# A change to a kernel

A Trainium2 kernel in Tile for eight cores. Each change is traced through the code before it is run; then its result is given, and at the end why.

## The inputs

From the reference program:

~~~python
D_MODEL = 1024
BATCH = 1
SEQ = 2048
DEPTH = 1
CTX_LEN = 256
GRID_W = 64
RET_HEADS = 4
RET_DK = 128
RET_DV = 128
RET_CHUNK = 128
RET_W = RET_HEADS * RET_DV
RET_SCALE = RET_DK ** -0.5
ATT_HEADS = 8
ATT_KV_HEADS = 2
ATT_GROUP = ATT_HEADS // ATT_KV_HEADS
ATT_HD = 64
ATT_W = ATT_HEADS * ATT_HD
ATT_SCALE = ATT_HD ** -0.5
Q_BLOCK = 128
MIX_W = RET_W + ATT_W
D_FF = 4 * D_MODEL
ROPE_BASE = 10000.0
EPS = 1e-6
RQ_OFF = 0
RK_OFF = RQ_OFF + RET_HEADS * RET_DK
RV_OFF = RK_OFF + RET_HEADS * RET_DK
RG_OFF = RV_OFF + RET_W
AQ_OFF = RG_OFF + RET_W
AK_OFF = AQ_OFF + ATT_W
AV_OFF = AK_OFF + ATT_KV_HEADS * ATT_HD
D_IN = AV_OFF + ATT_KV_HEADS * ATT_HD
SPLIT_IDX = [RK_OFF, RV_OFF, RG_OFF, AQ_OFF, AK_OFF, AV_OFF]
kernel_name = "hybrid_retention_gqa_dit_layer"
_drawn_inputs = setup_float32
def setup_float32(seed: int = 0) -> dict:
    key = jax.random.key(0)
    ks = jax.random.split(key, 17)
    f32 = jnp.float32
    nrm = lambda k, shape, s: jax.random.normal(k, shape, f32) * s
    base_rate = -(5.0 + jnp.arange(RET_HEADS, dtype=f32)) * np.float32(np.log(2.0))
    return {
        "x": nrm(ks[0], (BATCH, SEQ, D_MODEL), 1.0),
        "c": nrm(ks[1], (BATCH, D_MODEL), 1.0),
        "ctx": nrm(ks[2], (BATCH, CTX_LEN, D_MODEL), 1.0),
        "c_ctx": nrm(ks[3], (D_MODEL,), 1.0),
        "w_mod": nrm(ks[4], (DEPTH, D_MODEL, 6 * D_MODEL), 0.01),
        "b_mod": nrm(ks[5], (DEPTH, 6 * D_MODEL), 0.02),
        "norm1_g": 1.0 + nrm(ks[6], (DEPTH, D_MODEL), 0.02),
        "norm2_g": 1.0 + nrm(ks[7], (DEPTH, D_MODEL), 0.02),
        "w_in": nrm(ks[8], (DEPTH, D_MODEL, D_IN), D_MODEL ** -0.5),
        "w_out": nrm(ks[9], (DEPTH, MIX_W, D_MODEL), MIX_W ** -0.5),
        "ret_log_rate": base_rate[None, None, :] + nrm(ks[10], (DEPTH, 2, RET_HEADS), 0.05),
        "ret_gn_g": 1.0 + nrm(ks[11], (DEPTH, RET_W), 0.02),
        "q_norm_g": 1.0 + nrm(ks[12], (DEPTH, ATT_HD), 0.02),
        "k_norm_g": 1.0 + nrm(ks[13], (DEPTH, ATT_HD), 0.02),
        "w_ff1": nrm(ks[14], (DEPTH, D_MODEL, D_FF), D_MODEL ** -0.5),
        "w_ff2": nrm(ks[15], (DEPTH, D_FF, D_MODEL), D_FF ** -0.5),
        "final_norm_g": 1.0 + nrm(ks[16], (D_MODEL,), 0.02),
    }
def setup_float32(seed=0):
    import zlib
    import numpy as np
    out = dict(_drawn_inputs(seed))
    spreads = {}
    factors = {'ctx': 4.538,
     'c_ctx': 7.475,
     'norm1_g': 8.0,
     'norm2_g': 8.0,
     'ret_gn_g': 8.0,
     'q_norm_g': 8.0,
     'k_norm_g': 8.0,
     'final_norm_g': 2.86}
    for name, (base, spread) in spreads.items():
        noise = np.random.default_rng([zlib.crc32(name.encode()), seed]).standard_normal(out[name].shape)
        drawn = base * np.exp(spread * noise) if base else spread * noise
        out[name] = jnp.asarray(drawn.astype(out[name].dtype))
    for name, factor in factors.items():
        out[name] = (out[name] * factor).astype(out[name].dtype)
    return out
def setup_inputs():
    return {k: jnp.asarray(v).astype(jnp.bfloat16) for k, v in setup_float32(0).items()}
~~~

## The kernel

This version passes the check below. Parts that the changes do not touch are left out, as marked.

~~~python
import ml_dtypes
import numpy as np
import concourse.bass as bass
from concourse.libnrt import PhysicalAddress, get_dma_mask_from_physical, logical_to_physical_core_id
import concourse.tile as tile
from concourse import mybir
F = mybir.dt.float32
B = mybir.dt.bfloat16
AF = mybir.ActivationFunctionType
ALU = mybir.AluOpType
AX = mybir.AxisListType
GROUPS = [list(range(8))]
D = 1024
EPS = 1e-6
ALL = ("core_a", "core_b", "hbm")
RET_SCALE = 128 ** -0.5
ATT_SCALE = 64 ** -0.5
def bc(ap, dim, n):
    shape = list(ap.shape)
    shape[dim] = n
    return ap.broadcast_to(shape)
def input_shard_spec():
    return {
        "x": (None, ALL, None),
        "ctx": (None, ALL, None),
        "w_mod": (None, ALL, None),
        "c": (None, ALL),
        "c_ctx": (ALL,),
    }
def _tables():
    f32 = np.float32
    t = np.arange(2048, dtype=f32)
    def freqs(n):
        return (f32(10000.0) ** (-np.arange(n, dtype=f32) / f32(n))).astype(f32)
    ang = (t[:, None] * freqs(64)).astype(f32)
    row = np.repeat(np.arange(32, dtype=f32), 64)
    col = np.tile(np.arange(64, dtype=f32), 32)
# ... lines 38 to 58 left out
def kernel(tc, ins, outs):
# ... lines 60 to 66 left out
    ORDER = mybir.DependencyInfo(mybir.DependencyClass.NoSync, mybir.DependencyReason.DATA)
    SYNC = mybir.DependencyInfo(mybir.DependencyClass.Sync, mybir.DependencyReason.DATA)
    class InOrder:
        def __init__(self, eng):
            self.eng, self.on, self.last = eng, False, None
        def put(self, m):
            if self.on and self.last is not None:
                tc.add_manual_dep(m.ins, self.last.ins.name, ORDER, reason="order")
            self.last = m
            return m
        def __getattr__(self, name):
            f = getattr(self.eng, name)
            if name not in ORDERED:
                return f
            return lambda *a, **k: self.put(f(*a, **k))
    ORDERED = {"matmul", "transpose", "activation", "tensor_tensor", "tensor_scalar", "tensor_reduce", "tensor_copy",
               "scalar_tensor_tensor", "reciprocal", "bn_stats", "bn_aggr"}
    pe, act, vec, pool = InOrder(nc.tensor), InOrder(nc.scalar), InOrder(nc.vector), InOrder(nc.gpsimd)
# ... lines 85 to 87 left out
    sb = es.enter_context(tc.tile_pool(name="sb", bufs=1))
    ph = es.enter_context(tc.tile_pool(name="ph", bufs=1))
    ps = es.enter_context(tc.tile_pool(name="ps", bufs=1, space=bass.MemoryType.PSUM))
    dr = es.enter_context(tc.tile_pool(name="dr", bufs=1, space=bass.MemoryType.DRAM))
    def T(shape, dt, name, tag=None, bufs=1):
        return sb.tile(shape, dt, name=name, tag=tag or name, bufs=bufs)
    class Region:
        def __init__(self, pool, base):
            self.pool, self.top, self.at, self.turn = pool, base, {}, {}
        def __call__(self, shape, dt, name, tag=None, bufs=1, size=None):
            tag = tag or name
            if tag not in self.at:
                n = size or int(np.prod(shape[1:])) * (4 if dt == F else 2)
                n = (n + 31) // 32 * 32
                self.at[tag] = [self.top + i * n for i in range(bufs)]
                self.top += n * bufs
                self.turn[tag] = 0
            o = self.at[tag][self.turn[tag] % len(self.at[tag])]
            self.turn[tag] += 1
            return self.pool.tile(list(shape), dt, name=f"{name}_{self.turn[tag]}", tag=f"{tag}_{name}_{self.turn[tag]}", bufs=1, offset=o)
    EARLY_BYTES = 43232
    TE = Region(ph, 0)
    TA = Region(ph, EARLY_BYTES)
    def PA(dt=F, shape=(128, 2, 512)):
        return ps.tile(list(shape), dt, name="pa", tag="pa", bufs=2)
    def PB(dt=F, shape=(128, 512)):
        return ps.tile(list(shape), dt, name="pb", tag="pb", bufs=2)
    turn = {"n": 0, "both": True}
    def PC(dt=F, shape=(128, 512)):
        turn["n"] += 1
        tag = "po" if turn["both"] and turn["n"] % 2 else "pm"
        return ps.tile(list(shape), dt, name=tag, tag=tag, bufs=1)
    def PAh(dt=F, shape=(128, 512)):
        return PA(dt, shape)
    chain = []
    def bulk(dst, src, pace=True):
        d = sp.dma_start(out=dst, in_=src)
        if pace and len(chain) >= 3:
            tc.add_manual_dep(d.ins, chain[-3].ins.name, SYNC, reason="pace")
        chain.append(d)
    waiting, stepping = [], [False]
    def soon(f):
        if stepping[0]:
            waiting.append(f)
        else:
            f()
    cc_in = TE([128, 2], B, "cc_in")
    sp.dma_start(out=cc_in[:, 0:1], in_=ins["c"][:, :].rearrange("o p -> p o"))
    sp.dma_start(out=cc_in[:, 1:2], in_=ins["c_ctx"][:].unsqueeze(1))
    wm = [TE([128, 2048], B, f"wm{i}", tag="wm", bufs=2) for i in range(3)]
    bulk(wm[0][:], ins["w_mod"][0, :, 0:2048])
    x = T([128, 2, D], B, "x")
    for t in range(2):
        bulk(x[:, t, :], ins["x"][0, t * 128:(t + 1) * 128, :])
    cx = TE([32, D], B, "cx", tag="rb", size=4096)
    act.dma_start(out=cx[:], in_=ins["ctx"][0])
    rows = TE([64, 128], B, "rows")
    act.dma_start(out=rows[0:48, :], in_=ins["b_mod"][0].rearrange("(c p) -> c p", p=128))
    act.dma_start(out=rows[48:56, :], in_=ins["norm1_g"][0].rearrange("(c p) -> c p", p=128))
    act.dma_start(out=rows[56:64, :], in_=ins["norm2_g"][0].rearrange("(c p) -> c p", p=128))
    rate = T([128, 8], B, "rate")
    pool.dma_start(out=rate[:], in_=bc(ins["ret_log_rate"][:, :, :].rearrange("o d h -> o (d h)"), 0, 128))
    gk = TE([128, 64], B, "gk")
    pool.dma_start(out=gk[:], in_=bc(ins["k_norm_g"][:, :], 0, 128))
    gq = TE([128, 64], B, "gq")
    pool.dma_start(out=gq[:], in_=bc(ins["q_norm_g"][:, :], 0, 128))
    rope = TE([128, 2, 256], F, "rope")
    ctxpos = TE([128, 2], F, "ctxpos")
    rate_o = TE([128, 1], B, "rate_o")
# ... lines 157 to 167 left out
    def load_win(a, b):
        m = (a + b) // 2
        bulk(w_in[:, :, a:m], win_src[:, :, a:m])
        bulk(w_in[:, :, m:b], win_src[:, :, m:b])
    def later_loads(after):
        def small(eng_dma):
            tc.add_manual_dep(eng_dma.ins, after.ins.name, SYNC, reason="pace")
        n0 = len(chain)
# ... lines 176 to 193 left out
    ident = T([128, 128], B, "ident")
# ... lines 195 to 204 left out
    one = T([128, 1], F, "one")
    vec.memset(one[:], 1.0)
    scan_of = {}
    def scan_regs(e):
        epid = e.partition_id()
        way = e.snap(epid // 4, min_val=0, max_val=1)
        for i in range(8):
            scan_of[e, i] = e.snap(way * (7 - 2 * i) + i, min_val=min(i, 7 - i), max_val=max(i, 7 - i))
    scan_regs(pool)
    def rstd(dst, ss, scale):
        act.activation(dst, ss, AF.Ln, scale=scale, bias=eps[0:dst.shape[0], :])
        act.activation(dst, dst, AF.Exp, scale=-0.5)
    KA = [TA([128, 18, 128], B, f"ka{g}") for g in range(2)]
    QAs = [TA([128, 2, 128], B, f"QA{i}") for i in range(3)]
    warm = TA([128, 512], B, "warm", tag="gate0")
    vec.memset(warm[:], 0.0)
    wps = PA()[:, 0]
    def keep_warm(n, after=None):
        for i in range(n):
            m = pe.matmul(wps[:, 0:256], warm[:, 0:128], warm[:, 0:256], start=True, stop=True)
            if after is not None:
                tc.add_manual_dep(m.ins, after.ins.name, ORDER, reason="order")
    ce = TE([128, 2], F, "ce")
    act.activation(ce[:], cc_in[:], AF.Exp, scale=-1.0)
    vec.tensor_scalar(ce[:], ce[:], 1.0, 1e38, op0=ALU.add, op1=ALU.min)
    vec.reciprocal(ce[:], ce[:])
    cact = TE([128, 2], B, "cact")
    c_end = vec.tensor_tensor(cact[:], ce[:], cc_in[:], op=ALU.mult)
    keep_warm(20)
    m1 = PC()
    for ch in range(16):
        m1_end = pe.matmul(m1[:, 2 * ch:2 * ch + 2], wm[0][:, ch * 128:(ch + 1) * 128], cact[:], start=True, stop=True)
    mod1 = T([128, 32], F, "mod1")
    ev1 = vec.tensor_copy(mod1[:], m1[:, 0:32])
    mod1b = T([128, 9, 32], F, "mod1b", tag="mod1g")
    mod1g = mod1b[:, 0:8, :]
# ... lines 241 to 247 left out
    for t in range(2):
        act.activation(junk[:], x[:, t, :], AF.Square, accum_out=ssx[:, t:t + 1])
    cx2 = TE([32, D], F, "cx2", tag="q2", size=4096)
    m = vec.tensor_tensor(cx2[:], cx[:], cx[:], op=ALU.mult)
    tc.add_manual_dep(m.ins, c_end.ins.name, ORDER, reason="later")
    vec.tensor_reduce(ssx[0:32, 2:3], cx2[:], axis=AX.X, op=ALU.add)
    rs1 = T([128, 3], F, "rs1")
    rstd(rs1[:], ssx[:], 1.0 / D)
    xn = TE([128, 2, D], B, "xn", tag="ra")
    cxn = TE([32, D], B, "cxn", tag="q2", size=4096)
    for t in range(2):
        vec.tensor_scalar(xn[:, t, :], x[:, t, :], rs1[:, t:t + 1], None, op0=ALU.mult)
    vec.tensor_scalar(cxn[:], cx[:], rs1[0:32, 2:3], None, op0=ALU.mult)
    bt_ps = PC()
    pe.matmul(bt_ps[:, 0:64], rows[:], ident[0:64, 0:64], start=True, stop=True)
# ... lines 263 to 277 left out
    for ms in ([pool.memset(KA[g][64:128, :, :], 1.0) for g in range(2)] + [pool.memset(QAs[i][64:128], 0.0) for i in range(3)]):
        tc.add_manual_dep(ms.ins, m1r.ins.name, SYNC, reason="later")
# ... lines 280 to 291 left out
    def after_h(ins_, which):
        tc.add_manual_dep(ins_.ins, h_last[which].ins.name, ORDER, reason="later")
    rC, rS = rope[:, :, 0:128], rope[:, :, 128:256]
# ... lines 295 to 305 left out
        for hf in range(2):
            pool.tensor_tensor(sd[:, :, hf * 32:hf * 32 + 32], aS[:, :, hf * 32:hf * 32 + 32],
                               bc(g[:, 32 - hf * 32:64 - hf * 32].unsqueeze(1), 1, 2), op=ALU.mult)
    def proj(c0, n, dst_view):
        for t in range(2):
            for k in range(8):
                pe.matmul(dst_view(t), hT[:, k, t * 128:(t + 1) * 128], w_in[:, k, c0:c0 + n], start=(k == 0), stop=(k == 7))
    def proj_ctx(c0, n, dst):
        for k in range(8):
            pe.matmul(dst, hT[:, k, 256:288], w_in[:, k, c0:c0 + n], start=(k == 0), stop=(k == 7))
# ... lines 316 to 335 left out
    for hf in range(2):
# ... lines 337 to 356 left out
    kvg = TA([128, 8, 548], B, "kvg")
    vcg = TA([128, 2, 130], B, "vcg")
    with tc.collective(replica_groups=GROUPS, shared_outs=[kvg[:], vcg[:]], sems=2) as cc:
        i1 = cc.remote_dma_broadcast_einops(kvg[:], snd[:], remote_sem=cc.sems[0], repeat="R p f -> S p R f")
        i2 = cc.remote_dma_broadcast_einops(vcg[:], vcs[:], remote_sem=cc.sems[1], repeat="R (j p) c -> S (R p) j c", sizes=dict(j=2))
        cc.wait_inc(cc.sems[0], i1, acquire=[kvg[:]])
        cc.wait_inc(cc.sems[1], i2, acquire=[vcg[:]])
    lg = T([128, 8], F, "lg")
# ... lines 365 to 385 left out
    for h in range(4):
# ... lines 387 to 391 left out
        for jt in range(2):
            vec.tensor_tensor(Dm[:, h, jt * 384:jt * 384 + 128], e1[:], ident_s[:], op=ALU.add)
    aqp = PA()
    proj(2048, 512, lambda t: aqp[:, t, :])
    sqq = TE([128, 2, 512], F, "sqq", tag="ra")
    ssq = T([128, 2, 8], F, "ssq")
    rsq = T([128, 2, 8], F, "rsq")
    qa = [TA([128, 8, 65], B, f"qa{t}") for t in range(2)]
    qp = [TA([128, 4, 128], B, f"qp{t}") for t in range(2)]
    qf = [TE([128, 8, 64], F, f"qf{t}") for t in range(2)]
    qg = [TE([128, 8, 64], F, f"qg{t}") for t in range(2)]
    def q_rope(t, eng):
        act.activation(sqq[:, t], aqp[:, t], AF.Square)
        vec.tensor_reduce(ssq[:, t], sqq[:, t].rearrange("p (h d) -> p h d", h=8), axis=AX.X, op=ALU.add)
        rstd(rsq[:, t], ssq[:, t], 1.0 / 64)
        f, g = qf[t], qg[t]
        if eng is pool:
            act.activation(f[:].rearrange("p h d -> p (h d)"), aqp[:, t], AF.Copy)
            src = f[:]
        else:
            src = aqp[:, t].rearrange("p (h d) -> p h d", h=8)
        for hf in range(2):
            eng.tensor_tensor(g[:, :, hf * 32:hf * 32 + 32], src[:, :, 32 - hf * 32:64 - hf * 32],
                              bc(qS[:, t, hf * 32:hf * 32 + 32].unsqueeze(1), 1, 8), op=ALU.mult)
        eng.tensor_tensor(f[:], src, bc(qC[:, t].unsqueeze(1), 1, 8), op=ALU.mult)
        eng.tensor_tensor(f[:], f[:], g[:], op=ALU.add)
        eng.tensor_tensor(qa[t][:, :, 0:64], f[:], bc(rsq[:, t].unsqueeze(2), 2, 64), op=ALU.mult)
    qk_of = {}
    def q_sort(t):
        qk_of[t] = TE([128, 4, 2, 64], B, f"qk{t}")
        (vec if t == 0 else pool).tensor_copy(qk_of[t][:], qa[t][:, :, 0:64].rearrange("p (k i) d -> p i k d", k=2))
    def q_pairs(t):
        tp = PC(B, (128, 4, 128))
        qk = qk_of[t]
        for i in range(4):
            pe.transpose(tp[:, i, :], qk[:, i].rearrange("p k d -> p (k d)"), ident[:])
        soon(lambda: act.activation(qp[t][:], tp[:], AF.Copy))
    with tc.high_priority():
        q_rope(0, vec)
        q_sort(0)
        q_pairs(0)
    dqs = [TE([128, 4, 256], B, f"dqs{d_}", tag=f"q{'fg'[d_]}0") for d_ in range(2)]
    for d_ in range(2):
        for h in range(4):
            act.activation(dqs[d_][:, h, :], qpos[:, d_, :], AF.Exp, scale=lg[:, 4 * d_ + h:4 * d_ + h + 1])
    def rope_ret(eng, src, e, b, dst):
        first = None
        for t in range(2):
            for hf in range(2):
                m = eng.tensor_tensor(b[:, t, :, hf * 64:hf * 64 + 64], src[:, t, :, 64 - hf * 64:128 - hf * 64],
                                  bc(rS[:, t, hf * 64:hf * 64 + 64].unsqueeze(1), 1, 4), op=ALU.mult)
                first = first or m
            eng.tensor_tensor(e[:, t], src[:, t], bc(rC[:, t].unsqueeze(1), 1, 4), op=ALU.mult)
            eng.tensor_tensor(dst[:, t], e[:, t], b[:, t], op=ALU.add)
        return first
    def tr_ret(src, dst, hp):
        tp = PC(B, (128, 2, 256))
        for hh in range(2):
            for t in range(2):
                pe.transpose(tp[:, hh, t * 128:(t + 1) * 128], src[:, t, hp * 2 + hh, :], ident[:])
        soon(lambda: act.activation(dst[:, hp * 2:hp * 2 + 2, :], tp[:], AF.Copy))
    rkp = PA()
    proj(512, 512, lambda t: rkp[:, t, :])
    rk = TA([128, 2, 4, 128], B, "rk")
    rks = TE([128, 2, 4, 128], F, "rks", tag="rb")
    rkb = TE([128, 2, 4, 128], F, "rkb", tag="q2")
    rope_ret(vec, rkp[:].rearrange("p t (h d) -> p t h d", h=4), rks, rkb, rk)
    crp = PB(F, (128, 2, 128))
    for v_ in range(2):
# ... lines 461 to 468 left out
    for d_ in range(2):
# ... lines 470 to 490 left out
    for gi in range(2):
        vec.tensor_copy(g16[:, gi, :], m2s[:, 24 * gi:24 * gi + 8])
    rvw = T([128, 2, 4, 2, 128], B, "rvw", tag="x2")
    for d_ in range(2):
        pool.tensor_tensor(rvw[:, 1, :, d_, :], rv[:, 1], bc(wdecb[:, 1, d_, :].unsqueeze(2), 2, 128), op=ALU.mult)
    for h in range(4):
        for d_ in range(2):
            act.activation(rvw[:, 0, h, d_, :], rv[:, 0, h, :], AF.Copy, scale=wdecs[:, 0, d_, h:h + 1])
    q_rope(1, pool)
    q_sort(1)
    w_out = T([128, 8, D], B, "w_out", tag="w_out")
    wo_src = ins["w_out"][0].rearrange("(k p) n -> p k n", p=128)
    w1_src = ins["w_ff1"][0].rearrange("(k p) n -> p k n", p=128)
    for i in range(4):
        bulk(w_out[:, 2 * i:2 * i + 2, :], wo_src[:, 2 * i:2 * i + 2, :])
    for dst, src in ((gn, bc(ins["ret_gn_g"][:, :], 0, 128)), (fg, bc(ins["final_norm_g"][:].unsqueeze(0), 0, 128))):
        d = sp.dma_start(out=dst[:], in_=src)
        tc.add_manual_dep(d.ins, chain[-3].ins.name, SYNC, reason="pace")
    w1 = {}
    def load_w1a():
        w1["a"] = T([128, 8, 2048], B, "w1a", tag="w_in")
        for i in range(8):
            bulk(w1["a"][:, :, i * 256:(i + 1) * 256], w1_src[:, :, i * 256:(i + 1) * 256])
    def load_w1b():
        w1["b"] = ph.tile([128, 8, 2048], B, name="w1b", tag="w1b", bufs=1, offset=0)
        for i in range(8):
            bulk(w1["b"][:, :, i * 256:(i + 1) * 256], w1_src[:, :, 2048 + i * 256:2048 + (i + 1) * 256])
    def key_copy(g):
        r0 = g * 64
        vec.tensor_copy(KA[g][0:64, 0:16, :].rearrange("p (r c) q -> p r (c q)", r=8), kvg[r0:r0 + 64, :, 0:256])
        vec.tensor_copy(KA[g][0:64, 16:18, :].rearrange("p j (r q) -> p j r q", r=8),
                        kvg[r0:r0 + 64, :, 516:548].rearrange("p r (j q) -> p j r q", j=2))
    def vt(kt, g):
        if kt < 16:
            o = 256 + 130 * (kt % 2) + 65 * g
            return kvg[:, kt // 2, o:o + 65]
        return vcg[:, kt - 16, 65 * g:65 * g + 65]
    mix = [T([128, D], B, f"mix{t}") for t in range(2)]
    QA_of, mx_of, P_of = {}, {}, {}
    def scan_chunk(n_):
        u, c = n_ // 5, n_ % 5
        t, i = u // 4, u % 4
        if c == 0:
            mx_of[u] = TA([128, 2, 5], F, "mx", bufs=3)
        n = 512 if c < 4 else 256
        S = PA()
        for g in range(2):
            r0 = 64 * g
            rhs = kvg[r0:r0 + 64, 2 * c:2 * c + 2, 0:256] if c < 4 else kvg[r0:r0 + 64, :, 516:548]
            pe.matmul(S[:, g, 0:n], qp[t][r0:r0 + 64, i, :], rhs, start=True, stop=True)
        vec.tensor_reduce(mx_of[u][:, :, c:c + 1], S[:, :, 0:n], axis=AX.X, op=ALU.max)
        if c == 4:
            qav = qa[t][:].rearrange("p (k i) d -> p i k d", k=2)[:, i]
            vec.tensor_reduce(qav[:, :, 64:65], mx_of[u][:], axis=AX.X, op=ALU.max, negate=True)
    def scan_end(u):
        t, i = u // 4, u % 4
        QA_of[u] = QAs[u % 3]
        qav = qa[t][:].rearrange("p (k i) d -> p i k d", k=2)[:, i]
        tp = PB(B, (128, 2, 128))
        for g in range(2):
            pe.transpose(tp[0:65, g, :], qav[:, g], ident[:])
        act.activation(QA_of[u][0:65], tp[0:65], AF.Copy)
    def soft_bank(u, b):
        QA = QA_of[u]
        ST = PB(F, (128, 2, 2, 128))
        for k2 in range(2):
            for g in range(2):
                pe.matmul(ST[:, k2, g, :], KA[g][:, 2 * b + k2, :], QA[:, g, :], start=True, stop=True)
        P = TA([128, 2, 2, 128], B, "P", tag="P", bufs=4)
        act.activation(P[:], ST[:], AF.Exp)
        P_of[u, b] = P
    def soft_pv(u, b):
        O = O_of[0][:, u % 3]
        P = P_of[u, b]
        for k2 in range(2):
            for g in range(2):
                pe.matmul(O[:, g, :], P[:, k2, g, :], vt(2 * b + k2, g), start=(u % 3 == 0 and b == 0 and k2 == 0 and g == 0), stop=(b == 8 and k2 == 1),
                          skip_group_check=True)
    def soft_end(u):
        t, i = u // 4, u % 4
        O = O_of[0][:, u % 3]
        rl = TA([128, 2], F, "rl", tag="rl", bufs=2)
        vec.reciprocal(rl[:], O[:, :, 64:65].rearrange("p a b -> p (a b)"))
        vec.tensor_tensor(mix[t][:, 512:1024].rearrange("p (k i d) -> p i k d", k=2, i=4)[:, i], O[:, :, 0:64],
                          bc(rl[:].unsqueeze(2), 2, 64), op=ALU.mult)
    pend, O_of = [], []
    def flush():
        u, b = pend.pop(0)
        soft_pv(u, b)
        if b == 8:
            soft_end(u)
    ssend = T([128, 8, 2, 128], B, "ssend", tag="tmp")
    srecv = TA([128, 8, 2, 128], B, "srecv")
    def state_mm(h):
        sp_ps = PB(F, (128, 2, 2, 128))
        for t in range(2):
            pe.matmul(sp_ps[:, 0], rk[:, t, h, :], rvw[:, t, h], start=(t == 0), stop=(t == 1))
        pe.matmul(sp_ps[:, 1], crk[32 * h:32 * h + 32, :], crvw[32 * h:32 * h + 32], start=False, stop=True, skip_group_check=True)
        for d_ in range(2):
            scan_of["sent"] = act.activation(ssend[:, d_ * 4 + h], sp_ps[:, :, d_, :], AF.Copy)
    def state_send():
        with tc.collective(replica_groups=GROUPS, shared_outs=[srecv[:]], sems=1) as cc:
            inc = cc.remote_dma_broadcast_einops(srecv[:].rearrange("p r a f -> p r (a f)"), ssend[:].rearrange("p r a f -> p r (a f)"),
                                                 remote_sem=cc.sems[0], rearrange="R p S f -> S p R f")
            cc.wait_inc(cc.sems[0], inc, acquire=[srecv[:]])
            pool.put(cc.last_trigger)
    rqs = TE([128, 2, 4, 128], F, "rqs", tag="ra")
    rq = TA([128, 2, 4, 128], B, "rq")
    gate = [TA([128, 512], B, f"gate{t}") for t in range(2)]
    late_ps = {}
    def late_proj(what, t, k0, k1):
        c0 = 0 if what == "q" else 1536
        if k0 == 0:
            late_ps[what, t] = PA()[:, 0] if what == "g" and t else PC()
        rp = late_ps[what, t]
        rp = rp if isinstance(rp, bass.AP) else rp[:]
        for k in range(k0, k1):
            pe.matmul(rp, hT[:, k, t * 128:(t + 1) * 128], w_in[:, k, c0:c0 + 512], start=(k == 0), stop=(k == 7))
        if k1 == 8:
            if what == "q":
                act.activation(rqs[:, t].rearrange("p h d -> p (h d)"), rp, AF.Copy)
            else:
                vec.tensor_scalar(gate[t][:], rp, -80.0, None, op0=ALU.max)
    sg_of = {}
    def gate_act(t, part):
        if part == 0:
            sg_of[t] = TA([128, 512], F, "sg", tag="rkT") if t else TE([128, 512], F, "sg", tag="rb", size=4096)
            act.activation(sg_of[t][:], gate[t][:], AF.Exp, scale=-1.0)
        elif part == 1:
            act.activation(sg_of[t][:], sg_of[t][:], AF.Ln, bias=one[:])
        else:
            sg = sg_of[t]
            act.activation(sg[:], sg[:], AF.Exp, scale=-1.0)
            pool.tensor_tensor(sg[:], sg[:], gate[t][:], op=ALU.mult)
            pool.tensor_tensor(gate[t][:], sg[:], gn[:], op=ALU.mult)
    def state_scan():
# ... lines 627 to 637 left out
        with tc.collective(replica_groups=GROUPS, shared_outs=[frecv[:]], sems=1) as cc:
            inc = cc.remote_dma_broadcast_einops(frecv[:], fsend[:], remote_sem=cc.sems[0], rearrange="R p S f -> S p R f")
            cc.wait_inc(cc.sems[0], inc, acquire=[frecv[:]])
            pool.put(cc.last_trigger)
    frecv = TA([128, 8, 128], B, "frecv")
    rqT = TA([128, 4, 256], B, "rqT")
    rkT = TA([128, 4, 256], B, "rkT")
    sT = TA([128, 4, 2, 256], B, "sT")
    def head_scores(h):
        sc = PC(F, (128, 2, 256))
        for jt in range(2):
            pe.matmul(sc[:, jt, :], rkT[:, h, jt * 128:(jt + 1) * 128], rqT[:, h, :], start=(jt == 0), stop=True, skip_group_check=True)
        vec.tensor_tensor(sT[:, h], sc[:], Dm[:, h, :].rearrange("p (j i) -> p j i", j=2), op=ALU.mult)
    qd_of = {}
    def q_decay(d_):
        if d_ == 0:
            qd_of[0] = TA([128, 2, 4, 256], B, "qd", tag="srecv")
        qd = qd_of[0]
        pool.tensor_tensor(qd[:, d_], rqT[:], dqs[d_][:], op=ALU.mult)
    ro_of = {}
    def ret_out(t, part):
        if part == 0:
            ro_of[t] = PC(F, (128, 4, 128)), TA([128, 4, 6], F, "st_", tag="st_", bufs=2), TA([128, 4, 2], F, "mv", tag="mv", bufs=2)
        ro, st_, mv = ro_of[t]
        if part < 2:
            qd = qd_of[0]
            for h in range(2 * part, 2 * part + 2):
                for jt in range(2):
                    pe.matmul(ro[:, h, :], sT[:, h, jt, t * 128:(t + 1) * 128], rv[:, jt, h, :], start=(h == 0 and jt == 0), stop=False, skip_group_check=True)
                for d_ in range(2):
                    pe.matmul(ro[:, h, :], qd[:, d_, h, t * 128:(t + 1) * 128], frecv[:, d_ * 4 + h, :], start=False, stop=(d_ == 1), skip_group_check=True)
            return
        if part == 5:
            for h in range(4):
                vec.bn_stats(st_[:, h, :], ro[:, h, :])
            for h in range(4):
                vec.bn_aggr(mv[:, h, :], st_[:, h, :])
            return
        if part == 2:
            rg_ = TA([128, 4], F, "rg_", tag="rg_", bufs=2)
            rn = TA([128, 4, 128], F, "rn", tag="rq")
            ro_of[t, 1] = rn
            act.activation(rg_[:], mv[:, :, 1:2].rearrange("p a b -> p (a b)"), AF.Ln, bias=eps[:])
            act.activation(rg_[:], rg_[:], AF.Exp, scale=-0.5)
            pool.tensor_tensor(rn[:], gate[t][:].rearrange("p (h d) -> p h d", h=4), bc(rg_[:].unsqueeze(2), 2, 128), op=ALU.mult)
            return
        rn = ro_of[t, 1]
        for h in (2 * part - 6, 2 * part - 5):
            vec.scalar_tensor_tensor(mix[t][:, h * 128:(h + 1) * 128], ro[:, h, :], mv[:, h, 0:1], rn[:, h, :], op0=ALU.subtract, op1=ALU.mult)
    mixT = [None, None]
    x2 = [None, None]
    op_ = [None, None]
# ... lines 690 to 694 left out
    def out_a(t):
        mixT[t] = T([128, 8, 128], B, f"mixT{t}", tag="mixT" if t else "mixT0")
        mp = PC(B, (128, 8, 128))
        for k in range(8):
            pe.transpose(mp[:, k, :], mix[t][:, k * 128:(k + 1) * 128], ident[:])
        vec.tensor_copy(mixT[t][:], mp[:])
    def out_b(t, hf, bank, k0=0, k1=8):
        if k0 == 0:
            if hf == 0:
                x2[t] = T([128, D], F, f"x2_{t}", tag="x2" if t else "tmp")
            op_[t] = bank()
        op = op_[t]
        for k in range(k0, k1):
            pe.matmul(op[:], mixT[t][:, k, :], w_out[:, k, hf * 512:(hf + 1) * 512], start=(k == 0), stop=(k == 7))
        if k1 == 8:
            sl = slice(hf * 512, hf * 512 + 512)
            vec.tensor_tensor(x2[t][:, sl], op[:], gb[:, 0, sl], op=ALU.mult)
            (vec if t else pool).tensor_tensor(x2[t][:, sl], x2[t][:, sl], x[:, t, sl], op=ALU.add)
    def out_c(t, part):
        if part < 2:
            sl = slice(part * 512, part * 512 + 512)
            act.activation(junk[:, sl], x2[t][:, sl], AF.Square, accum_out=sh2[:, 2 * t + part:2 * t + part + 1])
            return
        if part == 2:
            vec.tensor_tensor(ss2[:, t:t + 1], sh2[:, 2 * t:2 * t + 1], sh2[:, 2 * t + 1:2 * t + 2], op=ALU.add)
            rstd(rs2[:, t:t + 1], ss2[:, t:t + 1], 1.0 / D)
            vec.tensor_scalar(xn2[:, t, :], x2[t][:], rs2[:, t:t + 1], None, op0=ALU.mult)
            return
        if t:
            h2T[1] = T([128, 8, 128], B, "h2T1", tag="hT")
        if t == 0:
            if part == 3:
                op_[0] = [PC(B, (128, 4, 256)), PAh(B, (128, 4, 256))]
                for k in range(8):
                    pe.transpose(op_[0][k % 2][:, k // 2, 0:128], xn2[:, t, k * 128:(k + 1) * 128], ident[:])
            for k in range(4 * part - 12, 4 * part - 8):
                src = op_[0][k % 2][:, k // 2, 0:128]
                if k % 2:
                    vec.tensor_scalar(h2T[t][:, k, :], src, A2[:, k:k + 1], m2s[:, 8 + k:9 + k], op0=ALU.mult, op1=ALU.add)
                else:
                    act.activation(h2T[t][:, k, :], src, AF.Identity, scale=A2[:, k:k + 1], bias=m2s[:, 8 + k:9 + k])
            return
        tps = [PC(B, (128, 4, 256)), PB(B, (128, 4, 256))]
        for k in range(8):
            pe.transpose(tps[k % 2][:, k // 2, 0:128], xn2[:, t, k * 128:(k + 1) * 128], ident[:])
        for k in range(8):
            src = tps[k % 2][:, k // 2, 0:128]
            if k % 2 == 0:
                vec.tensor_scalar(h2T[t][:, k, :], src, A2[:, k:k + 1], m2s[:, 8 + k:9 + k], op0=ALU.mult, op1=ALU.add)
            else:
                act.activation(h2T[t][:, k, :], src, AF.Identity, scale=A2[:, k:k + 1], bias=m2s[:, 8 + k:9 + k])
    aT = [None, None]
    ff_ps = {}
    def ffn1(t, q4, bank, u0=0, u1=4):
        if aT[t] is None:
            aT[t] = T([128, 32, 128], B, "aT1", tag="w_out") if t else ph.tile([128, 32, 128], B, name="aT0", tag="aT0", bufs=1, offset=32768)
# ... lines 751 to 758 left out
        if u1 == 4:
            def square():
                rl_ = T([128, 4, 128], B, "relu", tag="relu", bufs=2)
                if t == 0:
                    vec.tensor_scalar(rl_[:], fp[:], 0.0, None, op0=ALU.max)
                else:
                    act.activation(rl_[:], fp[:], AF.Relu)
                (pool if t == 0 else vec).tensor_tensor(aT[t][:, q4 * 4:q4 * 4 + 4, :], rl_[:], rl_[:], op=ALU.mult)
            square()
    def gate_rows():
        g_ps = PC(B, (128, 1024))
        pe.transpose(g_ps[0:16, 0:128], g16[:].rearrange("p a b -> p (a b)"), ident[:])
        def spread():
            act.activation(grow[:], g_ps[0:16, 0:128], AF.Copy)
            sp.dma_start(out=gdr[:], in_=grow[:])
            sp.dma_start(out=gb[:].rearrange("p a d -> p (a d)"), in_=bc(gdr[:].rearrange("a d -> (a d)").unsqueeze(0), 0, 128))
        soon(spread)
    grow = T([16, 128], B, "grow")
    gdr = dr.tile([16, 128], B, name="gdr")
    gb = T([128, 2, D], B, "gb")
    pe.on = act.on = vec.on = pool.on = True
    LEAD = 9
    scan_chunk(0)
    scan_chunk(1)
    late_proj("q", 0, 0, 4)
    scan_chunk(2)
    late_proj("q", 0, 4, 8)
    state_mm(0)
    state_mm(1)
    scan_chunk(3)
    state_mm(2)
    state_mm(3)
    state_send()
    key_copy(0)
    late_proj("q", 1, 0, 3)
    scan_chunk(4)
    key_copy(1)
    late_proj("q", 1, 3, 6)
    scan_chunk(5)
    late_proj("q", 1, 6, 8)
    rqb = TE([128, 2, 4, 128], F, "rqb", tag="q2")
    rope_ret(pool, rqs, rqs, rqb, rq)
    scan_end(0)
    scan_chunk(6)
    turn["both"] = False
    late_proj("g", 0, 0, 4)
    scan_chunk(7)
    late_proj("g", 0, 4, 8)
    scan_chunk(8)
    O_of.append(ps.tile([128, 3, 2, 65], F, name="O_all", tag="po", bufs=1))
    fill = {}
    def at(step, f, *a):
        fill.setdefault(step, []).append(lambda: f(*a))
    at(0, state_scan)
    for hp in range(2):
        at(2 * hp, tr_ret, rk, rkT, hp)
        at(5 + 2 * hp, tr_ret, rq, rqT, hp)
        at(11 + 2 * hp, q_decay, hp)
    at(9, q_pairs, 1)
    at(14, gate_rows)
    for h in range(4):
        at((11, 16, 20, 24)[h], head_scores, h)
    for i_ in range(3):
        at(17 + 3 * i_, gate_act, 0, i_)
        at(58 + 2 * i_, gate_act, 1, i_)
    for i_ in range(2):
        at(49 + i_, late_proj, "g", 1, 4 * i_, 4 * i_ + 4)
    at(25, load_w1b)
    at(51, load_w1a)
    for t in range(2):
        for part, st in zip((0, 1, 5, 2, 3, 4), ((28, 29, 29, 31, 33, 34), (57, 58, 59, 64, 66, 67))[t]):
            at(st, ret_out, t, part)
    at(39, out_a, 0)
    for i_ in range(2):
        at(41 + i_, out_b, 0, 0, PC, 4 * i_, 4 * i_ + 4)
        at(44 + i_, out_b, 0, 1, PC, 4 * i_, 4 * i_ + 4)
    at(44, out_c, 0, 0)
    at(48, out_c, 0, 1)
    at(49, out_c, 0, 2)
    at(52, out_c, 0, 3)
    at(53, out_c, 0, 4)
    for q in range(16):
        at(55 + q, ffn1, 0, 4 + q // 4, PAh, q % 4, q % 4 + 1)
    stepping[0] = True
    for st in range(72):
        u, b = st // 9, st % 9
        soft_bank(u, b)
        while waiting:
# ... lines 847 to 849 left out
            for _ in range(2 if b == 3 else 1):
                if len(pend) > 2:
                    flush()
        n0, n1 = LEAD + st * 5 // 9, LEAD + (st + 1) * 5 // 9
        for n_ in range(n0, min(n1, 40)):
            scan_chunk(n_)
        if b == 7 and u < 7:
            scan_end(u + 1)
        for f in fill.pop(st, []):
            f()
    stepping[0] = False
# ... lines 861 to 880 left out
    act.on = vec.on = pool.on = False
    w2_src = ins["w_ff2"][0].rearrange("(k p) n -> p k n", p=128)
    w2a = ph.tile([128, 16, D], B, name="w2a", tag="w2a", bufs=1, offset=EARLY_BYTES)
# ... lines 884 to 891 left out
    yg = [ph.tile([128, 8, D], B, name="yg0", tag="yg0", bufs=1, offset=0)]
    yg += [ph.tile([128, 8, n], B, name=f"yg{1 + q}", tag=f"yg{1 + q}", bufs=1, offset=o) for q, (n, o) in enumerate(((512, 16384), (256, 24576), (256, 28672)))]
    for g_ in yg:
        pool.memset(g_[:], 0.0)
    def gather(n_):
        dst = yg[n_]
        src = dst[:, 0]
# ... lines 899 to 917 left out
        for hf in range(2):
# ... lines 919 to 922 left out
    for hf in range(2):
        sl = slice(hf * 512, hf * 512 + 512)
# ... lines 925 to 933 left out
    pool.on = vec.on = True
    for q, (r0, m) in enumerate(((0, 64), (64, 32), (96, 32))):
        nb = 128 // m
        n = D // nb
        same = T([128, 128], F, f"same{m}")
# ... lines 939 to 956 left out
    pool.on = vec.on = False
    def piece_mm(q, f0, f1):
        r0, m, nb, n, fo_ = pieces[q][0:5]
        for f in range(f0, f1):
            for b_ in range(nb):
                mm = pe.matmul(fo_[b_ * m:b_ * m + m, 0:n], aT[1][:, f, r0:r0 + m],
                               (w2a if f < 16 else w2b)[:, f % 16, b_ * n:b_ * n + n], start=(f == 0), stop=(f == 31), skip_group_check=True)
        return mm
    def piece_out(q, after):
        r0, m, nb, n, fo_, same, rows2, x2p = pieces[q]
# ... lines 967 to 975 left out
        tc.add_manual_dep(mm.ins, after.ins.name, ORDER, reason="order")
# ... lines 977 to 995 left out
~~~

## The check

Each version is built for the chip and then run in the instruction-level simulator with its race detector on. The run must end, and the outputs must be finite and agree with the reference within bounds. A version can fail by a data race, a semaphore race, a deadlock, NaN or inf, wrong values, a read of memory that it has not written, or a refusal by the build. The simulator fills memory that was never written with NaN and refuses most reads of bytes that still belong to an earlier tile. Tile gives a tile its slot at its first write; tiles of one tag take their slots in the order in which the code first writes them, while other ready work may be reordered; a deadlock over slots is found when the kernel is built.

## Change 1, to the kernel above

~~~diff
--- before.py
+++ after.py
@@ -15,6 +15,8 @@
 ALL = ("core_a", "core_b", "hbm")
 RET_SCALE = 128 ** -0.5
 ATT_SCALE = 64 ** -0.5
+SAFE_BOUND = 30.0
+MARGIN = 1.02
 def bc(ap, dim, n):
     shape = list(ap.shape)
     shape[dim] = n
@@ -139,6 +141,10 @@
     x = T([128, 2, D], B, "x")
     for t in range(2):
         bulk(x[:, t, :], ins["x"][0, t * 128:(t + 1) * 128, :])
+    gk = TE([128, 64], B, "gk")
+    act.dma_start(out=gk[:], in_=bc(ins["k_norm_g"][:, :], 0, 128))
+    gq = TE([128, 64], B, "gq")
+    act.dma_start(out=gq[:], in_=bc(ins["q_norm_g"][:, :], 0, 128))
     cx = TE([32, D], B, "cx", tag="rb", size=4096)
     act.dma_start(out=cx[:], in_=ins["ctx"][0])
     rows = TE([64, 128], B, "rows")
@@ -147,10 +153,6 @@
     act.dma_start(out=rows[56:64, :], in_=ins["norm2_g"][0].rearrange("(c p) -> c p", p=128))
     rate = T([128, 8], B, "rate")
     pool.dma_start(out=rate[:], in_=bc(ins["ret_log_rate"][:, :, :].rearrange("o d h -> o (d h)"), 0, 128))
-    gk = TE([128, 64], B, "gk")
-    pool.dma_start(out=gk[:], in_=bc(ins["k_norm_g"][:, :], 0, 128))
-    gq = TE([128, 64], B, "gq")
-    pool.dma_start(out=gq[:], in_=bc(ins["q_norm_g"][:, :], 0, 128))
     rope = TE([128, 2, 256], F, "rope")
     ctxpos = TE([128, 2], F, "ctxpos")
     rate_o = TE([128, 1], B, "rate_o")
@@ -224,6 +226,16 @@
             m = pe.matmul(wps[:, 0:256], warm[:, 0:128], warm[:, 0:256], start=True, stop=True)
             if after is not None:
                 tc.add_manual_dep(m.ins, after.ins.name, ORDER, reason="order")
+    g2 = TE([128, 2, 64], F, "g2")
+    mg = T([128, 3], F, "mg")
+    for i, g_ in enumerate((gq, gk)):
+        vec.tensor_tensor(g2[:, i, :], g_[:], g_[:], op=ALU.mult)
+    vec.tensor_reduce(mg[:, 0:2], g2[:], axis=AX.X, op=ALU.max)
+    vec.tensor_tensor(mg[:, 2:3], mg[:, 0:1], mg[:, 1:2], op=ALU.mult)
+    tame = T([128, 1], mybir.dt.int32, "tame")
+    vec.tensor_scalar(tame[:], mg[:, 2:3], (SAFE_BOUND / (8 * MARGIN)) ** 2, None, op0=ALU.is_le)
+    tame_reg = nc.values_load(tame[0:1, 0:1], engines=[mybir.EngineType.DVE], min_val=0, max_val=1,
+                              skip_runtime_bounds_check_because="the value is the result of a comparison")
     ce = TE([128, 2], F, "ce")
     act.activation(ce[:], cc_in[:], AF.Exp, scale=-1.0)
     vec.tensor_scalar(ce[:], ce[:], 1.0, 1e38, op0=ALU.add, op1=ALU.min)
@@ -234,6 +246,8 @@
     m1 = PC()
     for ch in range(16):
         m1_end = pe.matmul(m1[:, 2 * ch:2 * ch + 2], wm[0][:, ch * 128:(ch + 1) * 128], cact[:], start=True, stop=True)
+    tame_pe = nc.values_load(tame[0:1, 0:1], engines=[mybir.EngineType.PE], min_val=0, max_val=1,
+                             skip_runtime_bounds_check_because="the value is the result of a comparison")
     mod1 = T([128, 32], F, "mod1")
     ev1 = vec.tensor_copy(mod1[:], m1[:, 0:32])
     mod1b = T([128, 9, 32], F, "mod1b", tag="mod1g")
@@ -248,8 +262,7 @@
     for t in range(2):
         act.activation(junk[:], x[:, t, :], AF.Square, accum_out=ssx[:, t:t + 1])
     cx2 = TE([32, D], F, "cx2", tag="q2", size=4096)
-    m = vec.tensor_tensor(cx2[:], cx[:], cx[:], op=ALU.mult)
-    tc.add_manual_dep(m.ins, c_end.ins.name, ORDER, reason="later")
+    pool.tensor_tensor(cx2[:], cx[:], cx[:], op=ALU.mult)
     vec.tensor_reduce(ssx[0:32, 2:3], cx2[:], axis=AX.X, op=ALU.add)
     rs1 = T([128, 3], F, "rs1")
     rstd(rs1[:], ssx[:], 1.0 / D)
@@ -397,9 +410,13 @@
     ssq = T([128, 2, 8], F, "ssq")
     rsq = T([128, 2, 8], F, "rsq")
     qa = [TA([128, 8, 65], B, f"qa{t}") for t in range(2)]
-    qp = [TA([128, 4, 128], B, f"qp{t}") for t in range(2)]
     qf = [TE([128, 8, 64], F, f"qf{t}") for t in range(2)]
     qg = [TE([128, 8, 64], F, f"qg{t}") for t in range(2)]
+    shift = T([128, 1], F, "shift")
+    act.activation(shift[:], mg[:, 2:3], AF.Ln)
+    act.activation(shift[:], shift[:], AF.Exp, scale=0.5)
+    for t in range(2):
+        vec.tensor_scalar(qa[t][:, :, 64:65], bc(shift[:].unsqueeze(2), 1, 8), -8 * MARGIN, None, op0=ALU.mult)
     def q_rope(t, eng):
         act.activation(sqq[:, t], aqp[:, t], AF.Square)
         vec.tensor_reduce(ssq[:, t], sqq[:, t].rearrange("p (h d) -> p h d", h=8), axis=AX.X, op=ALU.add)
@@ -416,32 +433,21 @@
         eng.tensor_tensor(f[:], src, bc(qC[:, t].unsqueeze(1), 1, 8), op=ALU.mult)
         eng.tensor_tensor(f[:], f[:], g[:], op=ALU.add)
         eng.tensor_tensor(qa[t][:, :, 0:64], f[:], bc(rsq[:, t].unsqueeze(2), 2, 64), op=ALU.mult)
-    qk_of = {}
-    def q_sort(t):
-        qk_of[t] = TE([128, 4, 2, 64], B, f"qk{t}")
-        (vec if t == 0 else pool).tensor_copy(qk_of[t][:], qa[t][:, :, 0:64].rearrange("p (k i) d -> p i k d", k=2))
-    def q_pairs(t):
-        tp = PC(B, (128, 4, 128))
-        qk = qk_of[t]
-        for i in range(4):
-            pe.transpose(tp[:, i, :], qk[:, i].rearrange("p k d -> p (k d)"), ident[:])
-        soon(lambda: act.activation(qp[t][:], tp[:], AF.Copy))
     with tc.high_priority():
         q_rope(0, vec)
-        q_sort(0)
-        q_pairs(0)
     dqs = [TE([128, 4, 256], B, f"dqs{d_}", tag=f"q{'fg'[d_]}0") for d_ in range(2)]
     for d_ in range(2):
         for h in range(4):
             act.activation(dqs[d_][:, h, :], qpos[:, d_, :], AF.Exp, scale=lg[:, 4 * d_ + h:4 * d_ + h + 1])
-    def rope_ret(eng, src, e, b, dst):
+    def rope_ret(eng, src, e, b, dst, ts=(0, 1)):
         first = None
-        for t in range(2):
+        for t in ts:
             for hf in range(2):
-                m = eng.tensor_tensor(b[:, t, :, hf * 64:hf * 64 + 64], src[:, t, :, 64 - hf * 64:128 - hf * 64],
+                st = src[t] if isinstance(src, dict) else src[:, t]
+                m = eng.tensor_tensor(b[:, t, :, hf * 64:hf * 64 + 64], st[:, :, 64 - hf * 64:128 - hf * 64],
                                   bc(rS[:, t, hf * 64:hf * 64 + 64].unsqueeze(1), 1, 4), op=ALU.mult)
                 first = first or m
-            eng.tensor_tensor(e[:, t], src[:, t], bc(rC[:, t].unsqueeze(1), 1, 4), op=ALU.mult)
+            eng.tensor_tensor(e[:, t], st, bc(rC[:, t].unsqueeze(1), 1, 4), op=ALU.mult)
             eng.tensor_tensor(dst[:, t], e[:, t], b[:, t], op=ALU.add)
         return first
     def tr_ret(src, dst, hp):
@@ -449,7 +455,7 @@
         for hh in range(2):
             for t in range(2):
                 pe.transpose(tp[:, hh, t * 128:(t + 1) * 128], src[:, t, hp * 2 + hh, :], ident[:])
-        soon(lambda: act.activation(dst[:, hp * 2:hp * 2 + 2, :], tp[:], AF.Copy))
+        vec.tensor_copy(dst[:, hp * 2:hp * 2 + 2, :], tp[:])
     rkp = PA()
     proj(512, 512, lambda t: rkp[:, t, :])
     rk = TA([128, 2, 4, 128], B, "rk")
@@ -497,7 +503,6 @@
         for d_ in range(2):
             act.activation(rvw[:, 0, h, d_, :], rv[:, 0, h, :], AF.Copy, scale=wdecs[:, 0, d_, h:h + 1])
     q_rope(1, pool)
-    q_sort(1)
     w_out = T([128, 8, D], B, "w_out", tag="w_out")
     wo_src = ins["w_out"][0].rearrange("(k p) n -> p k n", p=128)
     w1_src = ins["w_ff1"][0].rearrange("(k p) n -> p k n", p=128)
@@ -526,22 +531,28 @@
             return kvg[:, kt // 2, o:o + 65]
         return vcg[:, kt - 16, 65 * g:65 * g + 65]
     mix = [T([128, D], B, f"mix{t}") for t in range(2)]
-    QA_of, mx_of, P_of = {}, {}, {}
-    def scan_chunk(n_):
-        u, c = n_ // 5, n_ % 5
-        t, i = u // 4, u % 4
-        if c == 0:
-            mx_of[u] = TA([128, 2, 5], F, "mx", bufs=3)
-        n = 512 if c < 4 else 256
-        S = PA()
-        for g in range(2):
-            r0 = 64 * g
-            rhs = kvg[r0:r0 + 64, 2 * c:2 * c + 2, 0:256] if c < 4 else kvg[r0:r0 + 64, :, 516:548]
-            pe.matmul(S[:, g, 0:n], qp[t][r0:r0 + 64, i, :], rhs, start=True, stop=True)
-        vec.tensor_reduce(mx_of[u][:, :, c:c + 1], S[:, :, 0:n], axis=AX.X, op=ALU.max)
-        if c == 4:
-            qav = qa[t][:].rearrange("p (k i) d -> p i k d", k=2)[:, i]
-            vec.tensor_reduce(qav[:, :, 64:65], mx_of[u][:], axis=AX.X, op=ALU.max, negate=True)
+    QA_of, P_of = {}, {}
+    def scan_all():
+        qp = TA([128, 4, 128], B, "qp")
+        for t in range(2):
+            qk = TE([128, 4, 2, 64], B, "qk")
+            nc.vector.tensor_copy(qk[:], qa[t][:, :, 0:64].rearrange("p (k i) d -> p i k d", k=2))
+            tp = PC(B, (128, 4, 128))
+            for i in range(4):
+                nc.tensor.transpose(tp[:, i, :], qk[:, i].rearrange("p k d -> p (k d)"), ident[:])
+            nc.vector.tensor_copy(qp[:], tp[:])
+            for i in range(4):
+                mx = TA([128, 2, 5], F, "mx", bufs=2)
+                for c in range(5):
+                    n = 512 if c < 4 else 256
+                    S = PA()
+                    for g in range(2):
+                        r0 = 64 * g
+                        rhs = kvg[r0:r0 + 64, 2 * c:2 * c + 2, 0:256] if c < 4 else kvg[r0:r0 + 64, :, 516:548]
+                        nc.tensor.matmul(S[:, g, 0:n], qp[r0:r0 + 64, i, :], rhs, start=True, stop=True)
+                    nc.vector.tensor_reduce(mx[:, :, c:c + 1], S[:, :, 0:n], axis=AX.X, op=ALU.max)
+                qav = qa[t][:].rearrange("p (k i) d -> p i k d", k=2)[:, i]
+                nc.vector.tensor_reduce(qav[:, :, 64:65], mx[:], axis=AX.X, op=ALU.max, negate=True)
     def scan_end(u):
         t, i = u // 4, u % 4
         QA_of[u] = QAs[u % 3]
@@ -586,8 +597,12 @@
         for t in range(2):
             pe.matmul(sp_ps[:, 0], rk[:, t, h, :], rvw[:, t, h], start=(t == 0), stop=(t == 1))
         pe.matmul(sp_ps[:, 1], crk[32 * h:32 * h + 32, :], crvw[32 * h:32 * h + 32], start=False, stop=True, skip_group_check=True)
-        for d_ in range(2):
-            scan_of["sent"] = act.activation(ssend[:, d_ * 4 + h], sp_ps[:, :, d_, :], AF.Copy)
+        dst = ssend[:].rearrange("p (d h) a f -> p h d a f", d=2)[:, h]
+        src = sp_ps[:].rearrange("p a d f -> p d a f")
+        if h % 2:
+            act.activation(dst, src, AF.Copy)
+        else:
+            vec.tensor_copy(dst, src)
     def state_send():
         with tc.collective(replica_groups=GROUPS, shared_outs=[srecv[:]], sems=1) as cc:
             inc = cc.remote_dma_broadcast_einops(srecv[:].rearrange("p r a f -> p r (a f)"), ssend[:].rearrange("p r a f -> p r (a f)"),
@@ -595,20 +610,22 @@
             cc.wait_inc(cc.sems[0], inc, acquire=[srecv[:]])
             pool.put(cc.last_trigger)
     rqs = TE([128, 2, 4, 128], F, "rqs", tag="ra")
+    rqb = TE([128, 2, 4, 128], F, "rqb", tag="q2")
     rq = TA([128, 2, 4, 128], B, "rq")
     gate = [TA([128, 512], B, f"gate{t}") for t in range(2)]
     late_ps = {}
     def late_proj(what, t, k0, k1):
         c0 = 0 if what == "q" else 1536
         if k0 == 0:
-            late_ps[what, t] = PA()[:, 0] if what == "g" and t else PC()
+            late_ps[what, t] = PA()[:, 0]
         rp = late_ps[what, t]
         rp = rp if isinstance(rp, bass.AP) else rp[:]
         for k in range(k0, k1):
             pe.matmul(rp, hT[:, k, t * 128:(t + 1) * 128], w_in[:, k, c0:c0 + 512], start=(k == 0), stop=(k == 7))
         if k1 == 8:
             if what == "q":
-                act.activation(rqs[:, t].rearrange("p h d -> p (h d)"), rp, AF.Copy)
+                rp4 = rp.rearrange("p (h d) -> p h d", h=4)
+                rope_ret(vec, {t: rp4}, rqs, rqb, rq, (t,))
             else:
                 vec.tensor_scalar(gate[t][:], rp, -80.0, None, op0=ALU.max)
     sg_of = {}
@@ -644,7 +661,7 @@
     rkT = TA([128, 4, 256], B, "rkT")
     sT = TA([128, 4, 2, 256], B, "sT")
     def head_scores(h):
-        sc = PC(F, (128, 2, 256))
+        sc = PAh(F, (128, 2, 256))
         for jt in range(2):
             pe.matmul(sc[:, jt, :], rkT[:, h, jt * 128:(jt + 1) * 128], rqT[:, h, :], start=(jt == 0), stop=True, skip_group_check=True)
         vec.tensor_tensor(sT[:, h], sc[:], Dm[:, h, :].rearrange("p (j i) -> p j i", j=2), op=ALU.mult)
@@ -653,7 +670,7 @@
         if d_ == 0:
             qd_of[0] = TA([128, 2, 4, 256], B, "qd", tag="srecv")
         qd = qd_of[0]
-        pool.tensor_tensor(qd[:, d_], rqT[:], dqs[d_][:], op=ALU.mult)
+        vec.tensor_tensor(qd[:, d_], rqT[:], dqs[d_][:], op=ALU.mult)
     ro_of = {}
     def ret_out(t, part):
         if part == 0:
@@ -709,7 +726,7 @@
         if k1 == 8:
             sl = slice(hf * 512, hf * 512 + 512)
             vec.tensor_tensor(x2[t][:, sl], op[:], gb[:, 0, sl], op=ALU.mult)
-            (vec if t else pool).tensor_tensor(x2[t][:, sl], x2[t][:, sl], x[:, t, sl], op=ALU.add)
+            vec.tensor_tensor(x2[t][:, sl], x2[t][:, sl], x[:, t, sl], op=ALU.add)
     def out_c(t, part):
         if part < 2:
             sl = slice(part * 512, part * 512 + 512)
@@ -724,7 +741,7 @@
             h2T[1] = T([128, 8, 128], B, "h2T1", tag="hT")
         if t == 0:
             if part == 3:
-                op_[0] = [PC(B, (128, 4, 256)), PAh(B, (128, 4, 256))]
+                op_[0] = [PAh(B, (128, 4, 256)), PAh(B, (128, 4, 256))]
                 for k in range(8):
                     pe.transpose(op_[0][k % 2][:, k // 2, 0:128], xn2[:, t, k * 128:(k + 1) * 128], ident[:])
             for k in range(4 * part - 12, 4 * part - 8):
@@ -777,68 +794,53 @@
     gdr = dr.tile([16, 128], B, name="gdr")
     gb = T([128, 2, D], B, "gb")
     pe.on = act.on = vec.on = pool.on = True
-    LEAD = 9
-    scan_chunk(0)
-    scan_chunk(1)
-    late_proj("q", 0, 0, 4)
-    scan_chunk(2)
-    late_proj("q", 0, 4, 8)
-    state_mm(0)
-    state_mm(1)
-    scan_chunk(3)
-    state_mm(2)
-    state_mm(3)
+    late_proj("q", 0, 0, 8)
+    key_copy(0)
+    key_copy(1)
+    for arm in tc.Switch({mybir.EngineType.PE: tame_pe, mybir.EngineType.DVE: tame_reg}, 2):
+        if arm == 0:
+            scan_all()
+    for e_ in (pe, act, vec, pool):
+        e_.last = None
+    scan_end(0)
+    for h in range(4):
+        state_mm(h)
     state_send()
-    key_copy(0)
-    late_proj("q", 1, 0, 3)
-    scan_chunk(4)
-    key_copy(1)
-    late_proj("q", 1, 3, 6)
-    scan_chunk(5)
-    late_proj("q", 1, 6, 8)
-    rqb = TE([128, 2, 4, 128], F, "rqb", tag="q2")
-    rope_ret(pool, rqs, rqs, rqb, rq)
-    scan_end(0)
-    scan_chunk(6)
     turn["both"] = False
-    late_proj("g", 0, 0, 4)
-    scan_chunk(7)
-    late_proj("g", 0, 4, 8)
-    scan_chunk(8)
     O_of.append(ps.tile([128, 3, 2, 65], F, name="O_all", tag="po", bufs=1))
     fill = {}
     def at(step, f, *a):
         fill.setdefault(step, []).append(lambda: f(*a))
     at(0, state_scan)
+    for i_ in range(4):
+        at(i_, late_proj, "q", 1, 2 * i_, 2 * i_ + 2)
+        at(6 + i_, late_proj, "g", 0, 2 * i_, 2 * i_ + 2)
+        at(11 + i_, late_proj, "g", 1, 2 * i_, 2 * i_ + 2)
+        at(15 + 2 * i_, head_scores, i_)
     for hp in range(2):
-        at(2 * hp, tr_ret, rk, rkT, hp)
-        at(5 + 2 * hp, tr_ret, rq, rqT, hp)
-        at(11 + 2 * hp, q_decay, hp)
-    at(9, q_pairs, 1)
-    at(14, gate_rows)
-    for h in range(4):
-        at((11, 16, 20, 24)[h], head_scores, h)
+        at(4 + hp, tr_ret, rk, rkT, hp)
+        at(8 + 2 * hp, tr_ret, rq, rqT, hp)
+        at(24 + hp, q_decay, hp)
+    at(15, load_w1a)
+    at(26, load_w1b)
+    at(22, gate_rows)
     for i_ in range(3):
-        at(17 + 3 * i_, gate_act, 0, i_)
-        at(58 + 2 * i_, gate_act, 1, i_)
-    for i_ in range(2):
-        at(49 + i_, late_proj, "g", 1, 4 * i_, 4 * i_ + 4)
-    at(25, load_w1b)
-    at(51, load_w1a)
+        at(16 + 2 * i_, gate_act, 0, i_)
+        at(24 + 2 * i_, gate_act, 1, i_)
     for t in range(2):
-        for part, st in zip((0, 1, 5, 2, 3, 4), ((28, 29, 29, 31, 33, 34), (57, 58, 59, 64, 66, 67))[t]):
+        for part, st in zip((0, 1, 5, 2, 3, 4), ((28, 29, 29, 31, 33, 34), (47, 48, 49, 51, 52, 53))[t]):
             at(st, ret_out, t, part)
     at(39, out_a, 0)
     for i_ in range(2):
         at(41 + i_, out_b, 0, 0, PC, 4 * i_, 4 * i_ + 4)
         at(44 + i_, out_b, 0, 1, PC, 4 * i_, 4 * i_ + 4)
     at(44, out_c, 0, 0)
-    at(48, out_c, 0, 1)
-    at(49, out_c, 0, 2)
-    at(52, out_c, 0, 3)
-    at(53, out_c, 0, 4)
+    at(47, out_c, 0, 1)
+    at(48, out_c, 0, 2)
+    at(50, out_c, 0, 3)
+    at(51, out_c, 0, 4)
     for q in range(16):
-        at(55 + q, ffn1, 0, 4 + q // 4, PAh, q % 4, q % 4 + 1)
+        at(53 + q, ffn1, 0, 4 + q // 4, PAh, q % 4, q % 4 + 1)
     stepping[0] = True
     for st in range(72):
         u, b = st // 9, st % 9
@@ -850,9 +852,6 @@
             for _ in range(2 if b == 3 else 1):
                 if len(pend) > 2:
                     flush()
-        n0, n1 = LEAD + st * 5 // 9, LEAD + (st + 1) * 5 // 9
-        for n_ in range(n0, min(n1, 40)):
-            scan_chunk(n_)
         if b == 7 and u < 7:
             scan_end(u + 1)
         for f in fill.pop(st, []):
~~~

### Trace

1. Diff in order.
 - Constants SAFE_BOUND and MARGIN.
 - gk and gq loads move up and go from the pool queue to the act queue.
 - New tiles g2 (TE, 512 B), mg, tame (int32) and `tame_reg`; later `tame_pe`.
 - cx2 goes to pool and its manual dependency goes.
 - qp0/qp1 are removed; shift is added and writes column 64 of qa.
 - q_sort, q_pairs and scan_chunk are replaced by `scan_all` (tags qp, qk, mx, PSUM PC and PA).
 - rope_ret gains `ts`; tr_ret evacuates on vec.
 - state_mm makes one copy per head and drops `scan_of["sent"]`.
 - rqb moves up; late_proj uses PA and ropes from PSUM; head_scores uses PAh; q_decay and an out_b add go to vec; out_c part 3 uses two PAh tiles.
 - Prologue with a Switch, new fill steps, and no scan_chunk in the loop.

2. New operands at the top. `vec.tensor_tensor(g2[:, i, :], g_[:], g_[:]...)` reads gq and gk, written by the two act DMAs into the same names. The source is a partition broadcast without cast or accumulate; the Trainium skill's DMA page ties only transpose to HWDGE and cast and accumulate to SWDGE, so an act issue is allowed. mg[:, 0:2] is the reduce over X of [128,2,64], giving two columns; mg[:, 2:3] is their product. tame is a comparison result written as int32 in SBUF. Each byte has a writer before its reader.

3. Which arm runs? q_norm_g and k_norm_g are about 1 times 8, so the squared maxima are near 70 each and the product near 5000. The threshold is (30/8.16)^2 = 13.5, so tame = 0. `if arm == 0: scan_all()` runs for value 0: the exact maximum is used, as intended. Polarity is right. Had it been inverted, a shift near -8.16*70 = -570 could underflow every exponent.

4. Which engines does the arm use? Its instructions are nc.vector and nc.tensor only: tensor_copy, transpose, matmul, tensor_reduce. The Switch dictionary names PE and DVE, each with its own register, loaded from tame. No ACT or Pool work sits inside, so every engine with work in the arm branches. `e_.last = None` removes order edges to instructions before the block.

5. scan_all by hand.
 - t=0: qk gets qa[0][:, :, 0:64] permuted to [128,4,2,64]. tp is (128,4,128) bf16, 1024 B, one bank. Four transposes, copied to qp.
 - i=0, c=0: S is a PA tile, two banks. S[:,0,0:512] and S[:,1,0:512] are in separate banks, so row tiles 0 and 64 do not share one. rhs is kvg[r0:r0+64, 0:2, 0:256], 512 columns.
 - c=4: rhs is kvg[r0:r0+64, :, 516:548], 8*32 = 256, matching n. All ten mx entries are written before the final negated reduce into column 64.
 - t=1: qk, one slot, reused; its previous readers are the four transposes of t=0. qp is one tile overwritten after the t=0 matmuls, a tracked hazard. mx has two slots, turned over by reduces in the same arm.
 Nothing circular: each slot's last reader comes earlier in the arm.

6. Does qa hold its data at that point? qa[0] comes from q_rope(0, vec), qa[1] from q_rope(1, pool), both written before the Switch. Column 64 is first written by `vec.tensor_scalar(qa[t][:, :, 64:65], bc(shift[:].unsqueeze(2), 1, 8), ...)`: [128,1,1] widened to [128,8,1], shapes equal. The scan then overwrites it. scan_end(0) transposes 65 written columns, and scan_end(4) to scan_end(7) read qa[1] likewise. Column 64 closes by the scan's own last reduce.

7. Space. TE loses qk0 and qk1 (2048 B), gains qk (1024) and g2 (512): smaller. TA loses 2048+192, gains 1024+128: smaller. sb gains three tiny tiles. PSUM tags are unchanged: pa 4 banks, pb 2, po 1, pm 1, eight in all.

8. late_proj. `late_ps[what, t] = PA()[:, 0]` is one bank. For q, `rope_ret(vec, {t: rp4}, rqs, rqb, rq, (t,))`: st is rp4 [128,4,128]; each multiply has one PSUM input and rS or rC from SBUF, inside the page's limit of one PSUM tensor input per VectorE instruction. Then rqs+rqb goes to rq. rqb takes tag q2, whose former tile rkb is finished by the rk rope. With t=1 the indices are e[:,1], b[:,1], dst[:,1]. Q t=1 ends at step 3 (k 6..8).

9. PSUM overlap across steps. PA: q1 0-3, g0 6-9, g1 11-14, head_scores 15, 17, 19, 21, out_c 50-51 (two), ffn1 from 53 on. Never three open. PM with `both` False: tr_ret 4, 5, 8, 10; gate_rows 22, evacuated through `soon`; ret_out 0 at 28-34; out_a 39; out_b 41-42 and 44-45; ret_out 1 at 47-53. Would out_c part 3 at 50 wait for pm held until 53? It now takes PAh, so no cycle there.

10. Producers before readers. rkT at 4 and 5, rqT at 8 and 10, head_scores from 15, sT finished at 21, qd at 24 and 25, ret_out at 28. gate[0] at 9, gate_act 16/18/20; gate[1] at 14, gate_act 24/26/28. sg for t=1 takes rkT's slot at 24; its last reader is head_scores(3) at 21. rn takes rq's slot at 31; rq was last read at 10. qd in srecv's slot at 24 follows state_scan, called at 0.

11. Weight slots. load_w1a at 15 overwrites w_in; the last printed reader is late_proj("g",1) at 14. load_w1b at 26 covers offsets 0-32768; dqs is last read by q_decay at 25, sg_of[0] at 20, rope at 3. gate_rows' sp DMAs come in the code at about 23, ahead of w1b, and need nothing of w1b, so gb is not stuck. No DMA waits on something behind it.

12. state_mm. ssend viewed "p (d h) a f -> p h d a f", [:, h] gives [128,2,2,128] at index d*4+h; the source is permuted to d, a, f. Identical to the old two copies. `scan_of["sent"]` has no printed reader; state_scan is partly left out, as are other lines, so no guess.

13. out_b and out_c. x2 halves are written at 42 and 45; squares at 44 and 47, sum at 48, transposes at 50. The in-place add on vec follows the multiply on vec. cx2 on pool reads and writes SBUF only.

14. Weighing. No printed line yields a fault. The riskiest new access is the scan inside the Switch writing qa column 64 that scan_end reads outside; it closes by the arm having only PE and DVE work under both registers and by `scan_end(0)` standing after the block. Residual doubt sits in unseen readers of the dropped key and in the conditional's bookkeeping. Forecast: a pass.

Verdict before the run: it passes the check (chance of passing: 77 in 100).

### Result

The version passed the check.

## Why change 1 passed

A near version deadlocked:

~~~text
concourse.bass_interp.DeadlockException: Deadlock detected!
Tile yg0_2749 (needed by I-2753, InstMemset from kernel.py::894) is waiting for a slot of tag 'yg0' (without tag= or offset=, a tile's tag is its name) of pool 'ph' (bufs=1); live tiles on the bytes of that tag's free slots: w1b_1414.
Tile yg1_2750 (needed by I-2754, InstMemset from kernel.py::894) is waiting for a slot of tag 'yg1' (without tag= or offset=, a tile's tag is its name) of pool 'ph' (bufs=1); live tiles on the bytes of that tag's free slots: w1b_1414.
[cut]
~~~

From that version to this one:

~~~diff
--- before.py
+++ after.py
@@ -742,5 +742,5 @@
         if t == 0:
             if part == 3:
-                op_[0] = [PC(B, (128, 4, 256)), PAh(B, (128, 4, 256))]
+                op_[0] = [PAh(B, (128, 4, 256)), PAh(B, (128, 4, 256))]
                 for k in range(8):
                     pe.transpose(op_[0][k % 2][:, k // 2, 0:128], xn2[:, t, k * 128:(k + 1) * 128], ident[:])
~~~

Decided by pool slots and in-order engines, both read from the code. With `turn["both"] = False` every `PC` tile has tag "pm", which has one slot. `ret_out(1, ...)` takes it at step 47 and its last reads of `ro` are the `vec.scalar_tensor_tensor` calls at steps 52 and 53. `out_c(0, 3)` runs inside that span, at step 50.

This version keeps it right with `op_[0] = [PAh(B, (128, 4, 256)), PAh(B, (128, 4, 256))]`. Both "pa" slots are free by then (last `head_scores` at step 21), and part 4 finishes reading them at 51, before `ffn1` at 53.

In the near version the even tile was `PC`, so the k=0 transpose waited for `ro` to be released. The odd transposes stand behind it on `pe`; the `vec.tensor_scalar` calls of steps 50 and 51 need them, and on `vec` those stand before the reads of 52 and 53 that free "pm": a cycle.

The message names a later effect: the `yg0` and `yg1` memsets wait because `w1b_1414` is live, likely because its `ffn1` readers stood behind the stuck transposes. The part of it shown does not name "pm".

In the earlier passing kernel the same `PC` line ran at step 52, and `ret_out(1, 0)` came only at 57.

On a chip. No chip run of this version is shown, and a pass in the simulator leaves that open.

The trace in hindsight. The forecast was right. Step 9 decided it: it asked "Would out_c part 3 at 50 wait for pm held until 53?" and closed it with the `PAh` tiles, though it did not write out the cycle through `vec`. Step 14 ranked the Switch arm as the riskiest access, while the near run shows the slot choice was what could break. Step 10 on srecv's slot leaned on the left-out `state_scan`; step 11's "about 23" leaned on the partly left-out drain of `waiting`. For the check, the pass settles the doubts about `scan_of["sent"]` and the conditional.

To carry over. When a fill schedule is moved, list for each one-slot PSUM tag the step of the first write and of the last read of every tile, and check that no new tile of that tag is first written inside another's span on engines held in program order.
